# A change to a kernel

A Trainium2 kernel in raw Bass. Each change is traced through the code before it is run; then its result is given, and at the end why.

## The inputs

From the reference program:

~~~python
D_MODEL = 1024
BATCH = 1
SEQ = 512
DEPTH = 1
POOL_WINDOWS = (2, 4, 8, 16)
N_POOL_GROUPS = len(POOL_WINDOWS)
POOL_GROUP_DIM = D_MODEL // 8
POOL_WIDTH = N_POOL_GROUPS * POOL_GROUP_DIM
SSD_WIDTH = D_MODEL
SSD_HEAD_DIM = 64
SSD_HEADS = SSD_WIDTH // SSD_HEAD_DIM
SSD_GROUPS = 2
HEADS_PER_GROUP = SSD_HEADS // SSD_GROUPS
SSD_STATE = 128
SSD_CONV = 4
SSD_CHUNK = 128
CONV_DIM = SSD_WIDTH + 2 * SSD_GROUPS * SSD_STATE
MIX_WIDTH = POOL_WIDTH + SSD_WIDTH
IN_PROJ_DIM = POOL_WIDTH + SSD_WIDTH + CONV_DIM + SSD_HEADS
PEER_HEADS = 8
PEER_TOPK = 16
N_KEYS = 128
N_EXPERTS = N_KEYS * N_KEYS
D_KEY = 256
PEER_BLOCK = 128
N_MOD = 6
EPS = 1e-6
N_META = 16
CHUNK = 64
N_PAD = CHUNK - N_META
GLA_HEADS = 4
GLA_DK = 128
GLA_DV = 256
GLA_KEY = GLA_HEADS * GLA_DK
GLA_VAL = GLA_HEADS * GLA_DV
GATE_RANK = 16
GATE_TAU = 16.0
SSM_WIDTH = D_MODEL
SSM_GROUP = 16
SSM_GROUPS = SSM_WIDTH // SSM_GROUP
SSM_STATE = 64
D_FF = 4 * D_MODEL
Q_END = GLA_KEY
def setup_inputs(seed=0):
    out = dict(first_inputs(seed))
    for name, value in second_inputs(seed + 1).items():
        if name != "x":
            out[name + "_2"] = value
    return out
def setup_inputs(seed=0):
    import zlib
    import numpy as np
    out = dict(_drawn_inputs(seed))
    spreads = {}
    factors = {'norm_mix': 4.142,
     'norm_ffn': 4.466,
     'pool_b': 7.705,
     'conv_b': 4.951,
     'ssd_norm': 5.695,
     'a_re_2': 8.0,
     'b_re_2': 3.555,
     'b_im_2': 3.54,
     'c_re_2': 3.595,
     'c_im_2': 3.537,
     'b_glu_2': 4.681}
    for name, (base, spread) in spreads.items():
        noise = np.random.default_rng([zlib.crc32(name.encode()), seed]).standard_normal(out[name].shape)
        drawn = base * np.exp(spread * noise) if base else spread * noise
        out[name] = __import__('jax').numpy.asarray(drawn.astype(out[name].dtype))
    for name, factor in factors.items():
        out[name] = (out[name] * factor).astype(out[name].dtype)
    return out
~~~

## The kernel

This version passes the check below. Parts that the changes do not touch are left out, as marked.

~~~python
import numpy as np
from contextlib import ExitStack, contextmanager
import concourse.bass as bass
from concourse import mybir
F32 = mybir.dt.float32
F32R = mybir.dt.float32r
U32 = mybir.dt.uint32
ALU = mybir.AluOpType
ACT = mybir.ActivationFunctionType
AX = mybir.AxisListType
P = 128
D, T = 1024, 512
KT = D // P
EPS = 1e-6
POOL_G = 4
HEADS, HD = 16, 64
CH = 128
NCH = T // CH
PH, TOPK, NKEY = 8, 16, 128
SLOTS = PH * TOPK
META = 16
T2 = T + META
GLH, DV = 4, 256
GC = 64
GCH = [(0, META)] + [(META + GC * c, GC) for c in range(T // GC)]
S5G, S5H, S5N = 64, 16, 64
SB = 8
NB = T2 // SB
GP = P // S5H
ER = 4
EROUNDS = NKEY // ER
SPLIT_ORDER = [("d", 0), ("d", 1), ("u", 0), ("u", 1), ("d", 2), ("u", 2), ("d", 3), ("u", 3)]
CONST = {}
# ... lines 34 to 39 left out
NCONST = _at
PAR = {}
# ... lines 42 to 47 left out
NPAR = _at
TWO_PI = 2.0 * np.pi
MAGIC = 12582912.0
C1 = 6.28125
C2 = float(np.float32(TWO_PI - 6.28125))
PI_IN = 3.1415925
STAGES = {
# ... lines 55 to 58 left out
SPLIT = ("in2", "r2", "ogla", "glu", "out2", "ff1a", "ff2a", "ff1b", "ff2b")
NSLOT, SLOT = 4, 2048
SHARED = {
# ... lines 62 to 93 left out
PLACE = {}
# ... lines 95 to 97 left out
        assert _n not in PLACE
        PLACE[_n] = (_s, _at)
        _at += _w
class Sems:
    def __init__(self, nc, ctx):
        self.nc, self.ctx, self.made = nc, ctx, {}
    def __getitem__(self, name):
        name = PLACE.get(name, (name, 0))[0]
        if name not in self.made:
            self.made[name] = self.ctx.enter_context(self.nc.semaphore(name))
        return self.made[name]
    def base(self, name):
        return PLACE.get(name, (name, 0))[1]
FREE = "free"
class Turn:
    def __init__(self, eng, sems, own):
        self.eng, self.sems, self.own = eng, sems, own
        self.base, self.k, self.per, self.i = {}, {}, {}, None
    def do(self, ins, sem=None):
        if sem == FREE:
            return
        sem = sem or self.own
        later, sem = sem[0] == "~", sem.lstrip("~")
        ins.then_inc(self.sems[sem], 1)
        if self.i is None:
            self.base[sem] = self.base.get(sem, 0) + 1
            if later:
                return
            self.eng.wait_ge(self.sems[sem], self.sems.base(sem) + self.base[sem])
        else:
            self.k[sem] = self.k.get(sem, 0) + 1
            if later:
                return
            self.eng.wait_ge(self.sems[sem], self.i * self.per[sem] + (self.sems.base(sem) + self.base.get(sem, 0) + self.k[sem]))
    def wait(self, sem, value):
        self.eng.wait_ge(self.sems[sem], self.sems.base(sem) + value)
    @contextmanager
    def loop(self, n, **per):
        with self.eng.Fori(0, n) as i:
            self.i, self.per, self.k = i, per, {}
            yield i
            assert self.k == per, (self.k, per)
        self.i = None
        for sem, m in per.items():
            self.base[sem] = self.base.get(sem, 0) + m * n
def build(nc, io):
    ctx = ExitStack()
    with ctx:
        def sb(name, shape, dt=F32):
            return ctx.enter_context(nc.sbuf_tensor(name, shape, dt))
        S = Sems(nc, ctx)
        ARENA = 49408
        at = (nc.sbuf_base + 31) // 32 * 32
        A = nc.alloc_sbuf_tensor_at("arena", [P, ARENA], F32, offset=at)
        sb("fence", [P, ARENA + 8])
        PS = ctx.enter_context(nc.psum_tensor("psum", [P, 4096], F32))
        cst = sb("cst", [P, NCONST])
        par = sb("par", [P, NPAR])
        mod = sb("mod", [P, 48])
        gsc = sb("gsc", [P, 16])
        RS = sb("rs", [P, T2])
# ... lines 159 to 161 left out
        RING = 0
        X = NSLOT * SLOT
        XW = KT * T2
        H = X + XW
        R0 = H + XW
        def reg(off, n, parts=P):
            return A[0:parts, off:off + n]
        parts_r = {}
        def as_r(off, n, size, use="e"):
            for o in range(off, off + n, size):
                parts_r[use, o] = (size, nc.alloc_sbuf_tensor_at(f"{use}_r{o}", [P, size], F32R, offset=at + 4 * o))
        def rr(off, n, use="e"):
            o = max(o for w, o in parts_r if w == use and o <= off)
            assert off + n <= o + parts_r[use, o][0]
            return parts_r[use, o][1][:, off - o:off - o + n]
        def con(name, parts=P):
            a, w = CONST[name]
            return cst[0:parts, a:a + w]
        def pr(name, j=None):
            a, w = PAR[name]
            return par[:, a:a + w] if j is None else par[:, a + j:a + j + 1]
        def bank(b, w=512, parts=P):
            return PS[0:parts, b * 512:b * 512 + w]
        def pair(b, parts=P):
            return PS[0:parts, b * 1024:(b + 1) * 1024].rearrange("p (h x) -> p h x", h=2)[:, :, 0:T2 // 2]
        def halves(ap):
            return ap.rearrange("p (h x) -> p h x", h=2)
        def bc(ap, shape):
            return ap.broadcast_to(shape)
        ident = con("ident")
        ones = con("ones")
        causal = con("causal")
        XRAW = R0
        XRW = 4 + T
        CONV = XRAW + 12 * XRW
        Z = CONV + 12 * T
        YMIX = Z + 8 * T
        POOLU = YMIX + 12 * T
        PUW = 16 + T
        PTMP = POOLU + 4 * PUW
        SEL = PTMP + 2 * PUW
        XDTE = SEL + 2048
        CBM = XDTE + 3072
        assert CBM + 1024 <= ARENA
        XDT = XRAW
        MB_ = XRAW + 4096
        PWT = CBM + 1024
        assert PWT + 512 <= ARENA
        YTOK = POOLU
        HST = H
        BTOK = H + 3072
        ADA = POOLU
        CACT = YMIX
        DTB = YMIX + 4 * T
        QT = R0
        KEYS = QT + 16 * T
        SC = KEYS + 2048
        CAND = SC + 2048
        OH = CAND + 2048
        OH2 = OH + 2048
        PV = OH2 + 2048
        PUI = PV + 256
        PIF = PUI + 256
        TV = PIF + 256
        TU = TV + 128
        TF = TU + 3 * 128
        SELX = TF + 2 * 128
        GSTG = R0
        I1T, I2T, GT = X, X + T, X + 2 * T
        GB = 4
        OA, OB = RING + 4096, RING + 4096 + GB * 512
        YACC = R0
        GRING = YACC + 8 * T
        ACTB = GRING + ER * T
        WHI, WLO = ACTB + ER * T, ACTB + 2 * ER * T
        HHI = WLO + ER * T
        DHI, DLO = HHI + 8 * T, HHI + 8 * T + 2048
        UHI, ULO = DLO + 2048, DLO + 2048 + 4096
# ... lines 240 to 243 left out
        PROJ = R0
        PQ, PK, PVV, PU, PZG, PZS = (PROJ + T2 * n for n in (0, 4, 8, 16, 24, 32))
        TMP = PROJ + 40 * T2
        LA, DD, EE, QIN, KIN = (TMP + 4 * T2 * n for n in range(5))
        DEC = TMP + 20 * T2
        assert DEC + 36 <= ARENA
        KTOK, VTOK, ST, SM = DD, DD + 512, DD + 1536, LA
        RR = QIN
        UALL, YALL = PROJ, PROJ + 8 * T2
        Y8 = PROJ
        S5P = TMP
        WT, V9A, V9B, TT_, MSK = (S5P + 4096 + n for n in (0, 1152, 2304, 3456, 4480))
        WW, KALL = RING + 1024, RING + SLOT + 1024
        COS, SIN, SS, S2 = (S5P + 4096 + 5376 + 528 * n for n in range(4))
        RSX = COS
        assert S2 + 528 <= ARENA
        XN = H
        ANG, ANG2 = XN, XN + 528
        S5A = XN + 1056
        DT5, AR5, TH5, PH5, MG1, MG8, SN1, CS1, FR, FI = (S5A + 192 + 64 * n for n in range(10))
        BBP = S5A + 192 + 640
        LR, LI, LMG = BBP + 128, BBP + 128 + 576, RSX
        T5 = LI + 576
        assert T5 + 576 <= XN + XW
        FF, FFH = R0, R0 + 16 * T2
        ff = lambda m: (m % 4) * 4 * T2 + m // 4 * T2
        MO = R0 + 32 * T2
        XH1, XH2, XH3 = PZS, DD, R0 + 40 * T2
        for o_, size_, use_ in ((XN, T2, "l"), (XH3, T2, "l"), (XH1, T2, "p"), (XH2, XW, "p"), (PVV, T2, "p"),
                                (PU, T2, "p"), (PZG, T2, "p"), (FF, 4 * T2, "f")):
            as_r(o_, 32 * T2 if use_ == "f" else XW, size_, use_)
        for s_ in range(NSLOT):
            as_r(RING + s_ * SLOT + 1024, 1024, 1024, "l")
        MO2 = R0
        acol = small[:, 0:64]
        dtcol = small[:, 64:128]
        aend = small[:, 128:192]
        cdec = small[:, 192:256]
        eacs = small[:, 256:320]
        dtecol = small[:, 320:336]
        def wslot(s, kt, mcols=P):
            return reg(RING + s * SLOT, kt * mcols).rearrange("p (k m) -> p k m", k=kt)
# ... lines 286 to 299 left out
        def hi_lo(q):
            return RING + 2 * (q % 2) * SLOT + 1024, RING + (2 * (q % 2) + 1) * SLOT + 1024
        def load_split(sp, names):
            for name in names:
# ... lines 304 to 306 left out
                if first:
                    for s in range(NSLOT):
                        sp.dma_start(reg(RING + s * SLOT, 1024), src[s]).then_inc(S[f"w_in{s}"], 16)
                with sp.Fori(1 if first else 0, nt * parts // NSLOT) as i:
                    for s in range(NSLOT):
# ... lines 312 to 334 left out
        def rounds(i, m):
            return 0 if i is None else i * m
        def weights_hi(tn, name, i, v):
            parts = STAGES[name][2]
            s = v % NSLOT
            tn.wait(f"w_in{s}", rounds(i, 16 * parts) + 16 * (arr[name][s] + v // NSLOT + 1))
            tn.wait("unit_done", rounds(i, 4 * parts) + (units[name] + v - 1))
            tn.do(nc.scalar.activation(rr(hi_lo(v)[0], 1024, "l"), reg(RING + s * SLOT, 1024), ACT.Copy), "l_hi")
        def load_stage(sp, name):
# ... lines 344 to 347 left out
            if first:
                for s in range(NSLOT):
                    sp.dma_start(reg(RING + s * SLOT, n), src[s]).then_inc(S[f"w_in{s}"], 16)
            with sp.Fori(1 if first else 0, nt * parts // NSLOT) as i:
                for s in range(NSLOT):
# ... lines 353 to 372 left out
        def evacuate(tn, name, first, n, op, ahead=False):
            parts = STAGES[name][2]
            with tn.loop(n // 4, bank_free=4, **({"l_hi": 4} if ahead else {})) as i:
                for j in range(4):
                    tn.wait("unit_done", i * (4 * parts) + (units[name] + parts * (first + j + 1)))
                    op(j, i)
                    if ahead:
                        weights_hi(tn, name, i, first + j + 2)
        def ev(tn, name, first):
            tn.base["bank_free"] = 4 + tiles[name] + first
        def s5_count(i, u, m, c=0):
            return m * u + c if i is None else i * (2 * m) + (m * u + c)
        def s5_at(i, u, off, n):
            return A[:, off + n * u:off + n * (u + 1)] if i is None else A[:, bass.ds(i * (2 * n) + (off + n * u), n)]
        block = ctx.enter_context(nc.Block())
        @block.sync
        def _(sp):
            load_stage(sp, "in")
            load_stage(sp, "out")
            load_stage(sp, "query")
            def tile(src, i, r):
                return src[r] if i is None else src[bass.ds(i * ER + r, 1)].rearrange("o p n -> (o p) n")
            def load_down(i):
                for r in range(ER):
                    if i is not None:
                        sp.wait_ge(S["d_lo"], S.base("d_lo") + i * ER + (r - 3))
                    sp.dma_start(reg(RING + r * 1024, 1024), tile(io["down"], i, r)).then_inc(S[f"down_in{r}"], 16)
            def load_gates(i):
                for r in range(ER):
                    if i is not None:
                        sp.wait_ge(S["e_w"], S.base("e_w") + i * ER + (r - 3))
                    sp.dma_start(reg(GRING + r * T, T), tile(io["gates"], i, r)).then_inc(S[f"g_in{r}"], 16)
            def load_up(i):
                for r in range(ER):
                    if i is not None:
                        sp.wait_ge(S["u_lo"], S.base("u_lo") + i * ER + (r - 3))
                    sp.dma_start(reg(RING + 4096 + r * 1024, 1024), tile(io["up"], i, r)).then_inc(S[f"up_in{r}"], 16)
# ... lines 410 to 436 left out
        def _(pool):
            def alone(sem, value):
                pool.wait_ge(S["small_in"], 48)
                pool.wait_ge(S[sem], S.base(sem) + value)
# ... lines 441 to 470 left out
            def low(raw, hi, lo, ready, done, i, r):
                pool.wait_ge(S[ready], S.base(ready) + i * ER + (r + 1))
                nc.gpsimd.tensor_tensor(rr(lo, 1024), reg(raw, 1024), rr(hi, 1024).bitcast(F32), ALU.subtract)\
                    .then_inc(S[done], 1)
# ... lines 475 to 484 left out
            def lows(q, n):
                def one(i, q):
                    hi, lo = hi_lo(q)
                    pool.wait_ge(S["l_hi"], S.base("l_hi") + rounds(i, NSLOT) + (q + 1))
                    nc.gpsimd.tensor_tensor(rr(lo, 1024, "l"), reg(RING + q % NSLOT * SLOT, 1024),
                                            rr(hi, 1024, "l").bitcast(F32), ALU.subtract).then_inc(S["l_lo"], 1)
                if n >= NSLOT:
                    with pool.Fori(0, n // NSLOT) as i:
                        for s in range(NSLOT):
                            one(i, q + s)
                for s in range(n // NSLOT * NSLOT, n):
                    one(None, q + s)
# ... lines 497 to 513 left out
            for s in range(SB):
                pool.dma_start(yd[s], A[s * S5H:(s + 1) * S5H, YALL:YALL + S5G * NB]
                               .rearrange("p (g c) -> p g c", g=S5G)).then_inc(S["y_out"], 16)
            pool.wait_ge(S["y_out"], S.base("y_out") + 16 * SB)
            pool.dma_start(reg(Y8, 8 * T2).rearrange("p (t x) -> p t x", t=8),
                           io["y_d"].rearrange("t p x -> p t x")).then_inc(S["y8_in"], 16)
            lows(su["glu"], SPLITS - su["glu"])
            pool.wait_ge(S["fin"], S.base("fin") + 1)
            pool.dma_start(io["out"].rearrange("(k p) t -> p k t", p=P),
                           A[:, X:X + XW].rearrange("p (k t) -> p k t", k=KT)[:, :, META:T2]).then_inc(S["stored"], 16)
            pool.wait_ge(S["stored"], S.base("stored") + 16)
        @block.scalar
        def _(act):
# ... lines 527 to 529 left out
            def act_(out, in_, f, sem=None, **kw):
                do(sc.activation(out, in_, f, **kw), sem)
            def norm_root(out, src_bank, sem, scale=1.0 / D):
                act_(out, src_bank, ACT.Sqrt, sem, scale=scale, bias=EPS)
# ... lines 534 to 568 left out
            for h in range(HEADS):
                wait("seg", h + 1)
                m = reg(MB_ + (h % 2) * T, T)
                act_(m, m, ACT.Relu, scale=-1.0)
                act_(m, m, ACT.Exp, "dec_e", scale=-1.0)
            wait("yt_ready", 8)
            act_(reg(XRAW, 8 * T), reg(YMIX + 4 * T, 8 * T), ACT.Square, "sq2")
            wait("ss2", 1)
# ... lines 577 to 609 left out
                def gelu(r):
                    wait("e_u", i * ER + (r + 1))
                    wait("e_w", i * ER)
                    act_(reg(ACTB + r * T, T), bank(r), ACT.Gelu, "e_g")
# ... lines 614 to 656 left out
            def ev_u(j, i):
                dst = A[:, bass.ds(i * (4 * T2) + (PU + j * T2), T2)].rearrange("p (s c) -> p c s", s=SB)
                for h in range(2):
                    src = bank(2 * j + h, T2 // 2).rearrange("p (c s) -> p c s", s=SB)
                    act_(dst[:, h * NB // 2:(h + 1) * NB // 2, :], src, ACT.Copy, "bank_free" if h else None)
# ... lines 662 to 696 left out
            def s5_W():
                act_(reg(WW, 512), bank(0), ACT.Copy, "s5_W")
                act_(reg(WW + 512, 512), bank(1), ACT.Copy, "s5_W")
            def s5_part(i, u, more):
                wait("s5_Smm", s5_count(i, u, 1, 1))
                act_(halves(reg(SS, 528)), pair(3), ACT.Copy, "s5_S")
                wait("s5_Kmm", s5_count(i, u, 1, 1))
                wait("T_in", s5_count(i, u, 16 * SB))
                act_(reg(KALL, 512, 16), bank(2, 512, 16), ACT.Copy, "s5_K")
                act_(reg(KALL + 512, 512, 16), bank(3, 512, 16), ACT.Copy, "s5_K")
                wait("s5_ang", s5_count(i, u, 1, 1))
                act_(reg(SIN, 528), reg(ANG, 528), ACT.Sin, "s5_cs")
                act_(reg(COS, 528), reg(ANG2, 528), ACT.Sin, "s5_cs")
                if more:
                    wait("s5_Wmm", s5_count(i, u, 1, 2))
                    s5_W()
                wait("s5_ymm", s5_count(i, u, 1, 1))
                act_(halves(s5_at(i, u, YALL, 528)), pair(2), ACT.Copy, "s5_y")
# ... lines 715 to 745 left out
            def hidden(name, n=16):
                with tn.loop(n // 4, bank_free=4, l_hi=4) as i:
                    for j in range(4):
                        wait("unit_done", i * 4 + (units[name] + j + 1))
                        act_(halves(A[:, bass.ds(i * T2 + (FF + j * 4 * T2), T2)]), pair(j), ACT.Relu, "bank_free")
                        weights_hi(tn, name, i, j + 2)
# ... lines 752 to 773 left out
        def _(pe):
            mm = nc.tensor.matmul
            def w_(sem, v):
                pe.wait_ge(S[sem], S.base(sem) + v)
            def tok(off, w=T):
                return lambda k, c0, cw: A[:, off + k * w + c0:off + k * w + c0 + cw]
            def sumsq(src, n, w, out, sem, start=True):
                cols = [(0, w)] if w <= 512 else [(0, w // 2), (w // 2, w // 2)]
                for h, (c0, cw) in enumerate(cols):
                    for k in range(n):
                        last = mm(bank(out + h, cw), ones, reg(src + k * w + c0, cw), start=(k == 0), stop=(k == n - 1))
                last.then_inc(S[sem], 1)
            def drained(name):
                w_("bank_free", 4 + tiles[name] + STAGES[name][0])
            def T_(out, in_, n):
                return nc.tensor.transpose(out, in_, cst[0:n, 0:n])
            w_("small_in", 48)
            def ssd_diag(h):
                w_("mdec", h + 1)
                w_("xdt", 8)
                for c in range(NCH):
                    last = mm(bank(2 + c)[:, (h % 8) * HD:(h % 8 + 1) * HD], reg(MB_ + (h % 2) * T + c * CH, CH),
                              reg(XDT + c * 1024 + h * HD, HD), start=True, stop=True)
                last.then_inc(S["diag_mm"], 1)
# ... lines 798 to 877 left out
            def scores(tb):
                w_("sc_set", 4 * tb)
                for hh in range(16):
                    last = mm(bank(hh // 4)[:, (hh % 4) * P:(hh % 4 + 1) * P], reg(QT + hh * T + tb * P, P),
                              reg(KEYS + hh * P, P), start=True, stop=True)
                last.then_inc(S["sc_mm"], 1)
# ... lines 884 to 988 left out
            def s5_W():
                for g in range(GP):
                    last = T_(bank(g // 4)[:, (g % 4) * P:(g % 4 + 1) * P], reg(WT + g * P, P), P)
                last.then_inc(S["s5_Wmm"], 1)
            def s5_part(i, u, more):
                pe.wait_ge(S["s5_W"], S.base("s5_W") + s5_count(i, u, 2, 2))
                for g in range(GP):
                    uc = s5_at(i, u, UALL, GP * NB)[:, g * NB:(g + 1) * NB]
                    last = mm(bank(6 + g // 4)[:, (g % 4) * NB:(g % 4 + 1) * NB], reg(WW + g * P, P), uc,
                              start=True, stop=True)
                last.then_inc(S["s5_Smm"], 1)
                pe.wait_ge(S["s5_S"], S.base("s5_S") + s5_count(i, u, 1, 1))
                for h in range(2):
                    last = mm(bank(6 + h, 264), swap, reg(SS + h * 264, 264), start=True, stop=True)
                last.then_inc(S["s5_Zmm"], 1)
                v9 = (V9A, V9B)[u % 2]
                pe.wait_ge(S["s5_V9"], S.base("s5_V9") + s5_count(i, u, 1, 1))
                for g in range(GP):
                    last = mm(bank(2 + g // 4, 512, 16)[:, (g % 4) * P:(g % 4 + 1) * P], reg(BBP + g * 16, 16),
                              reg(v9 + g * 144, P), start=True, stop=True)
                last.then_inc(S["s5_Kmm"], 1)
                pe.wait_ge(S["s5_w"], S.base("s5_w") + s5_count(i, u, 1, 1))
                for h in range(2):
                    last = mm(bank(6 + h, 264), swap, reg(S2 + h * 264, 264), start=True, stop=True)
                last.then_inc(S["s5_Zmm"], 1)
                if more:
                    pe.wait_ge(S["s5_WT"], S.base("s5_WT") + s5_count(i, u, 1, 2))
                    s5_W()
                pe.wait_ge(S["s5_y"], S.base("s5_y") + s5_count(i, u, 1))
                pe.wait_ge(S["s5_H"], S.base("s5_H") + s5_count(i, u, 1, 1))
                pe.wait_ge(S["T_in"], S.base("T_in") + s5_count(i, u, 16 * SB, 16 * SB))
                for g in range(GP):
                    o = bank(4 + g // 4)[:, (g % 4) * NB:(g % 4 + 1) * NB]
                    uc = s5_at(i, u, UALL, GP * NB)[:, g * NB:(g + 1) * NB]
                    mm(o, reg(TT_ + g * P, P), uc, start=True, stop=False)
                    last = mm(o[:, 1:NB], reg(v9 + g * 144 + 16, P), reg(SS + g * NB, NB - 1), start=False, stop=True)
                last.then_inc(S["s5_ymm"], 1)
# ... lines 1026 to 1053 left out
        def _(dve):
# ... lines 1055 to 1057 left out
            def tt(out, a, b, op, sem=None):
                do(v.tensor_tensor(out, a, b, op), sem)
            def ts(out, a, s1, s2, op0, op1=None, sem=None):
                do(v.tensor_scalar(out, a, s1, s2, op0, op1) if op1 is not None else
                   v.tensor_scalar(out, a, s1, s2, op0), sem)
            def stt(out, a, s, b, op0, op1, sem=None):
                do(v.scalar_tensor_tensor(out, a, s, b, op0, op1), sem)
            def three(off, a, b=None):
                return reg(off, a * b).rearrange("p (a b) -> p a b", a=a)
            v.memset(tick[:, 0:1], 0.0).then_inc(S["bank_free"], 4)
            v.memset(tick[:, 1:2], 0.0).then_inc(S["g_mm"], GB)
            v.memset(tick[:, 2:3], 0.0).then_inc(S["g_evac"], GB)
            v.memset(tick[:, 3:4], 0.0).then_inc(S["e_acc"], 4)
            tn.base["e_acc"] = 4
            for m in range(12):
# ... lines 1073 to 1075 left out
            def mod_row(n):
                wait(f"ada_in{n % 8}", 16 * (n // 8 + 1))
                do(v.tensor_tensor_reduce(out=reg(CACT + 1024, D), in0=reg(ADA + (n % 8) * 1024, D), in1=reg(CACT, D),
                                          scale=1.0, scalar=0.0, op0=ALU.mult, op1=ALU.add,
                                          accum_out=mod[:, n:n + 1]), "mod_done")
            for n in range(16):
                mod_row(n)
            b_ada = pr("b_ada")
            tt(mod[:, 0:16], mod[:, 0:16], b_ada[:, 0:16], ALU.add)
            stt(gsc[:, 0:8], mod[:, 8:16], 1.0, pr("norm_mix"), ALU.add, ALU.mult)
            wait("rt1", 1)
            do(v.reciprocal(RS[:, 0:T], RS[:, 0:T]))
            wait("ss1", 1)
            def modulated(out, src, shift0, sem):
                for k in range(KT):
                    stt(reg(out + k * T, T), reg(src + k * T, T), gsc[:, k:k + 1], RS[:, 0:T], ALU.mult, ALU.mult)
                    ts(reg(out + k * T, T), reg(out + k * T, T), mod[:, shift0 + k:shift0 + k + 1], None, ALU.add,
                       sem=sem)
            modulated(H, X, 0, "h_ready")
            for n in range(16, 48):
                mod_row(n)
            tt(mod[:, 16:48], mod[:, 16:48], b_ada[:, 16:48], ALU.add)
            for m in range(4):
                do(v.memset(reg(POOLU + m * PUW, 16), 0.0))
            for m in range(2):
                do(v.memset(reg(PTMP + m * PUW, 16), 0.0))
            for m in range(12):
                wait("bank_free", 4 + tiles["in"] + m + 1)
                cw = PAR["conv_w"][0] + 4 * m
                src = XRAW + m * XRW + 1
                out = reg(CONV + m * T, T)
                ts(out, reg(src, T), par[:, cw:cw + 1], None, ALU.mult)
                for k in range(1, 4):
                    stt(out, reg(src + k, T), par[:, cw + k:cw + k + 1], out, ALU.mult, ALU.add,
# ... lines 1110 to 1139 left out
            stt(dt_, dtx, 0.0, dacs, ALU.max, ALU.add)
            ts(small[0:16, 324:325], small[0:16, 323:324], -1.0, None, ALU.mult)
            ts(dtx, dt_, small[0:16, 324:325], None, ALU.mult)
            do(v.tensor_tensor_scan(dacs, con("mask128", 16), dtx, 0.0, ALU.mult, ALU.add), "acs")
            ends = dacs.rearrange("p (c l) -> p c l", c=NCH)[:, :, CH - 1:CH].rearrange("p c o -> p (c o)")
            tt(small[0:16, 0:64].rearrange("p (h c) -> p h c", h=16),
               bc(cst[0:16, 0:16].unsqueeze(2), [16, 16, NCH]), bc(ends.unsqueeze(1), [16, 16, NCH]), ALU.mult, "aend_x")
            wait("acol_mm", 1)
            do(v.tensor_copy(small[:, 0:192], bank(6)[:, 0:192]), "acol_set")
            def cols(ap16, w):
                return bc(ap16.unsqueeze(2), [P, ap16.shape[1], w])
            for c in range(NCH):
                for b in range(2):
                    wait("xs_mm", 2 * c + b + 1)
                    tt(reg(XDT + c * 1024 + b * 512, 512).rearrange("p (h d) -> p h d", h=8),
                       bank(b).rearrange("p (h d) -> p h d", h=8),
                       cols(dtcol[:, c * 16 + b * 8:c * 16 + b * 8 + 8], HD), ALU.mult, "xdt")
            ae = aend.rearrange("p (h c) -> p h c", h=16)
            for c in range(3):
                tt(dtecol, ae[:, :, c:c + 1].rearrange("p h c -> p (h c)"), acol[:, c * 16:(c + 1) * 16], ALU.subtract,
                   "dte_x")
                wait("dte", c + 1)
                tt(reg(XDTE + c * 1024, 1024).rearrange("p (h d) -> p h d", h=16),
                   reg(XDT + c * 1024, 1024).rearrange("p (h d) -> p h d", h=16), cols(dtecol, HD), ALU.mult, "xdte")
            for g in range(2):
                wait("cb_mm", g + 1)
                tt(three(CBM + g * 512, 4, P), bank(2 + g).rearrange("p (c l) -> p c l", c=4),
                   bc(causal.unsqueeze(1), [P, 4, P]), ALU.mult, "cbm")
            wait("cdec", 1)
            cd = cdec.rearrange("p (h c) -> p h c", h=16)
            for c in range(3):
                for g in range(2):
                    wait("st_mm", 2 * c + g + 1)
                    hs = reg(HST + c * 1024 + g * 512, 512)
                    if c == 0:
                        do(v.tensor_copy(hs, bank(4 + g)), "hst")
                    else:
                        dk = cd[:, g * 8:(g + 1) * 8, c:c + 1].rearrange("p h c -> p (h c)")
                        tt(hs.rearrange("p (h d) -> p h d", h=8),
                           reg(HST + (c - 1) * 1024 + g * 512, 512).rearrange("p (h d) -> p h d", h=8),
                           cols(dk, HD), ALU.mult)
                        tt(hs, hs, bank(4 + g), ALU.add, "hst")
            ac3 = acol.rearrange("p (c h) -> p c h", c=4)
            wait("eacs", 1)
            for g in range(2):
                for h in range(8 * g, 8 * g + 9):
                    if h < 8 * g + 8:
                        wait("row_mm", h + 1)
                        if h >= 2:
                            wait("diag_mm", h - 1)
                        m = reg(MB_ + (h % 2) * T, T).rearrange("p (c l) -> p c l", c=4)
                        tt(m, bank(h % 2).rearrange("p (c l) -> p c l", c=4),
                           bc(ac3[:, :, h:h + 1], [P, 4, P]), ALU.subtract, "seg")
                    if h > 8 * g:
                        wait("dec_e", h)
                        m = reg(MB_ + ((h - 1) % 2) * T, T)
                        tt(m, m, reg(CBM + g * 512, 512), ALU.mult, "mdec")
                wait("diag_mm", 8 * (g + 1))
                for c in range(NCH):
                    y = reg(YTOK + c * 512, 512)
                    if c == 0:
                        if g:
                            wait("yt_mm", 4)
                        do(v.tensor_copy(y, bank(2)), "ytok")
                    else:
                        wait("yoff_mm", 3 * g + c)
                        tt(y.rearrange("p (h d) -> p h d", h=8), bank(6).rearrange("p (h d) -> p h d", h=8),
                           cols(eacs[:, c * 16 + 8 * g:c * 16 + 8 * g + 8], HD), ALU.mult, "yoff")
                        tt(y, y, bank(2 + c), ALU.add, "ytok")
                for m in range(4):
                    k = 4 * g + m
                    wait("yt_mm", k + 1)
                    y = reg(YMIX + (4 + k) * T, T)
                    stt(y, reg(CONV + k * T, T), pr("d_skip", k), bank(m % 2), ALU.mult, ALU.add)
                    tt(y, y, reg(Z + k * T, T), ALU.mult, "yt_ready")
            wait("rt2", 1)
            do(v.reciprocal(RS[:, 0:T], RS[:, 0:T]))
            for k in range(KT):
                y = reg(YMIX + (4 + k) * T, T)
                stt(y, y, pr("ssd_norm", k), RS[:, 0:T], ALU.mult, ALU.mult, "~ymix" if k < 7 else "ymix")
            for g in range(POOL_G):
                wait("pool_mm", g + 1)
                ts(reg(YMIX + g * T, T), bank(2 * (g % 2)), pr("pool_b", g), pr("pool_scale", g), ALU.add, ALU.mult,
                   "pool_out")
            ev(tn, "out", 0)
            evacuate(tn, "out", 0, 8, lambda j, i: stt(
                A[:, bass.ds(i * (4 * T) + (X + j * T), T)], bank(2 * j), mod[:, bass.ds(i * 4 + (16 + j), 1)],
                A[:, bass.ds(i * (4 * T) + (X + j * T), T)], ALU.mult, ALU.add, "bank_free"))
            do(v.memset(tick[:, 4:5], 0.0), "x1_ready")
            stt(gsc[:, 0:8], mod[:, 32:40], 1.0, pr("norm_ffn"), ALU.add, ALU.mult)
            wait("rt3", 1)
            do(v.reciprocal(RS[:, 0:T], RS[:, 0:T]))
            modulated(H, X, 24, "h2_ready")
            def top16(rows, vals, idx, sem):
                def each(f, sem=None):
                    for n, s in enumerate(rows):
                        v0, v1 = reg(vals + n * 16, 8), reg(vals + n * 16 + 8, 8)
                        u0, u1 = (reg(idx + n * 16 + m, 8).bitcast(U32) for m in (0, 8))
                        do(f(s, v0, v1, u0, u1), sem if n == len(rows) - 1 else FREE)
                each(lambda s, v0, v1, u0, u1: v.max(v0, s))
                each(lambda s, v0, v1, u0, u1: v.max_index(u0, v0, s))
                each(lambda s, v0, v1, u0, u1: v.match_replace(s, v0, s, -3.0e38))
                each(lambda s, v0, v1, u0, u1: v.max(v1, s))
                each(lambda s, v0, v1, u0, u1: v.max_index(u1, v1, s), sem)
# ... lines 1244 to 1288 left out
            for k in range(0, 8 * T, 2 * T):
                do(v.tensor_copy(rr(HHI + k, 2 * T), reg(H + k, 2 * T)))
                tt(rr(H + k, 2 * T), reg(H + k, 2 * T), rr(HHI + k, 2 * T).bitcast(F32), ALU.subtract,
                   "hsplit" if k == 6 * T else FREE)
            do(v.memset(reg(YACC, 8 * T), 0.0))
            with tn.loop(EROUNDS, dve_own=2 * ER, e_w=ER, e_acc=8) as i:
                for r in range(ER):
                    wait(f"g_in{r}", i * 16 + 16)
                    wait("e_g", i * ER + (r + 1))
                    if r == 0:
                        wait("e_y", i * 8)
                    a_ = reg(ACTB + r * T, T)
                    tt(a_, a_, reg(GRING + r * T, T), ALU.mult)
                    do(v.tensor_copy(rr(WHI + r * T, T), a_))
                    tt(rr(WLO + r * T, T), a_, rr(WHI + r * T, T).bitcast(F32), ALU.subtract, "e_w")
                for d in range(KT):
                    wait("e_y", i * 8 + (d + 1))
                    tt(reg(YACC + d * T, T), reg(YACC + d * T, T), bank(4 + d % 4), ALU.add, "e_acc")
            wait("unspilled", 16)
            for k in range(KT):
                y = reg(YACC + k * T, T)
                stt(y, y, mod[:, 40 + k:41 + k], reg(X + k * T, T), ALU.mult, ALU.add,
                    "~xf_ready" if k < 7 else "xf_ready")
            wait("rt4", 1)
            do(v.reciprocal(RS[:, 0:T], RS[:, 0:T]))
            for k in range(KT):
                stt(reg(X + k * T2 + META, T), reg(YACC + k * T, T), pr("norm_final", k), RS[:, 0:T], ALU.mult, ALU.mult,
                    "~h2in" if k < 7 else "h2in")
            def norm2(src, gname, sem, rt, out=XN):
                wait(rt, 1)
                do(v.reciprocal(RS[:, 0:T2], RS[:, 0:T2]))
                for k in range(KT):
                    stt(reg(out + k * T2, T2), reg(src + k * T2, T2), pr(gname, k), RS[:, 0:T2], ALU.mult, ALU.mult,
                        ("~" + sem if k < 7 else sem) if sem else (FREE if k < 7 else None))
            wait("meta_in", 16)
            norm2(X, "g_mix_pre", "xn_ready", "rt5")
            def in_parts(src, hi, sem, use="p", use_hi="l", before=None):
                for k in range(KT):
                    do(v.tensor_copy(rr(hi + k * T2, T2, use_hi), reg(src + k * T2, T2)), FREE if k < 7 else None)
                if before:
                    wait(before, 1)
                for k in range(KT):
                    tt(rr(src + k * T2, T2, use), reg(src + k * T2, T2), rr(hi + k * T2, T2, use_hi).bitcast(F32),
                       ALU.subtract, FREE if k < 7 else sem)
# ... lines 1333 to 1403 left out
            do(v.memset(reg(TT_, 1024), 0.0), "ogla_out")
            def reduced(x, t, n):
                ts(t, x, 1.0 / TWO_PI, MAGIC, ALU.mult, ALU.add)
                ts(t, t, MAGIC, None, ALU.subtract)
                stt(x, t, -C1, x, ALU.mult, ALU.add)
                stt(x, t, -C2, x, ALU.mult, ALU.add)
                ts(x, x, -PI_IN, PI_IN, ALU.max, ALU.min)
# ... lines 1411 to 1454 left out
            PB, QB, PC, QC = (S5P + 1024 * n for n in range(4))
# ... lines 1456 to 1461 left out
            tt(b3(V9A), b3(QB), f3(FI), ALU.mult)
            tt(b3(PB), b3(PB), f3(FR), ALU.mult)
            tt(b3(QB), b3(QB), f3(FR), ALU.mult)
            tt(reg(PB, 1024), reg(PB, 1024), reg(V9A, 1024), ALU.add)
            tt(reg(QB, 1024), reg(QB, 1024), reg(WT, 1024), ALU.subtract)
            def outer(out, l, b, n, sem=None):
                for g in range(GP):
                    tt(out[:, g], bc(l[:, g, 0:n].unsqueeze(2), [P, n, S5H]), bc(b[:, g, :].unsqueeze(1), [P, n, S5H]),
                       ALU.mult, sem if g == GP - 1 else FREE)
            def part(i, u, off, n):
                return s5_at(i, u, off, n).rearrange("p (g h) -> p g h", g=GP)
            def gsh(off, n):
                return reg(off, n * P).rearrange("p (g s h) -> p g s h", g=GP, s=n)
            def s5_WT(i, u):
                tmp = (V9A, V9B)[u % 2]
                outer(gsh(WT, SB), part(i, u, LR, 72), part(i, u, PB, 128), SB)
                outer(gsh(tmp, SB), part(i, u, LI, 72), part(i, u, QB, 128), SB)
                tt(reg(WT, 1024), reg(WT, 1024), reg(tmp, 1024), ALU.add, "s5_WT")
            def s5_tables(i, u):
                v9 = (V9A, V9B)[u % 2]
                wait("s5_Wmm", s5_count(i, u, 1, 1))
                outer(gsh(v9, SB + 1), part(i, u, LR, 72), part(i, u, PC, 128), SB + 1, FREE)
                do(v.tensor_copy(reg(BBP, 128), s5_at(i, u, PB, 128)), FREE)
                outer(gsh(WT, SB + 1), part(i, u, LI, 72), part(i, u, QC, 128), SB + 1)
                tt(reg(v9, 1152), reg(v9, 1152), reg(WT, 1152), ALU.add, "s5_V9")
                tt(three(ANG, GP, NB), bc(con("cidx").unsqueeze(1), [P, GP, NB]),
                   bc(s5_at(i, u, PH5, 8).unsqueeze(2), [P, GP, NB]), ALU.mult)
                ts(reg(ANG2, 528), reg(ANG, 528), np.pi / 2, None, ALU.add)
                reduced(reg(ANG, 528), reg(T5, 528), 528)
                reduced(reg(ANG2, 528), reg(T5, 528), 528)
                do(v.memset(tick[:, 4:5], 0.0), "s5_ang")
                tt(three(MSK, GP, NB), bc(con("cmask").unsqueeze(1), [P, GP, NB]),
                   bc(s5_at(i, u, MG8, 8).unsqueeze(2), [P, GP, NB]), ALU.mult)
            def s5_part(i, u, more):
                wait("s5_cs", s5_count(i, u, 2, 2))
                wait("s5_S", s5_count(i, u, 1, 1))
                wait("s5_Zmm", s5_count(i, u, 2, 1))
                tt(reg(SS, 528), reg(SS, 528), reg(COS, 528), ALU.mult, FREE)
                tt(halves(reg(S2, 528)), halves(reg(SIN, 528)), pair(3), ALU.mult)
                tt(reg(SS, 528), reg(SS, 528), reg(S2, 528), ALU.add)
                do(v.tensor_tensor_scan(reg(S2, 528), reg(MSK, 528), reg(SS, 528), 0.0, ALU.mult, ALU.add), "s5_w")
                if more:
                    s5_WT(i, u + 1)
                wait("s5_Zmm", s5_count(i, u, 2, 2))
                tt(reg(SS, 528), reg(S2, 528), reg(COS, 528), ALU.mult, FREE)
                tt(halves(reg(T5, 528)), halves(reg(SIN, 528)), pair(3), ALU.mult)
                tt(reg(SS, 528), reg(SS, 528), reg(T5, 528), ALU.subtract, "s5_H")
                if more:
                    s5_tables(i, u + 1)
            s5_WT(None, 0)
            s5_tables(None, 0)
            with tn.loop(3, dve_own=38, s5_WT=2, s5_ang=2, s5_V9=2, s5_w=2, s5_H=2) as i:
                s5_part(i, 0, True)
                s5_part(i, 1, True)
            s5_part(None, 6, True)
            s5_part(None, 7, False)
            wait("y8_in", 16)
            for m in range(8):
                y = reg(Y8 + m * T2, T2)
                stt(y, reg(PU + m * T2, T2), pr("d_skip_2", m), y, ALU.mult, ALU.add, "~s5_out")
            wait("gs", 8)
            in_parts(PU, XH3, "gs_split")
            wait("bank_free", 4 + tiles["glu"] + 16)
            tt(reg(Y8, XW), reg(Y8, XW), reg(YALL, XW), ALU.mult)
            tt(reg(Y8, XW), reg(Y8, XW), reg(PZS, XW), ALU.mult)
            tt(reg(PZG, XW), reg(PZG, XW), reg(Y8, XW), ALU.add)
            in_parts(PZG, XH3, "mixed")
            def residual(src, gname, rt, sem):
                wait(rt, 1)
                do(v.reciprocal(RS[:, 0:T2], RS[:, 0:T2]))
                for k in range(KT):
                    s = reg(src + k * T2, T2)
                    stt(s, s, pr(gname, k), RS[:, 0:T2], ALU.mult, ALU.mult, FREE if k < 7 else None)
                for k in range(KT):
                    tt(reg(X + k * T2, T2), reg(X + k * T2, T2), reg(src + k * T2, T2), ALU.add, "~" + sem if k < 7 else sem)
# ... lines 1537 to 1550 left out
            def add_mo(j, i):
                o = halves(A[:, bass.ds(i * (4 * T2) + (MO + j * T2), T2)])
                tt(o, o, pair(j), ALU.add, "bank_free")
# ... lines 1554 to 1560 left out
    def put(name, a):
        o, w = CONST[name]
        c[:, o:o + w] = a
# ... lines 1564 to 1586 left out
def tiled(w, kt=8):
    K, M = w.shape
    return np.ascontiguousarray(w.reshape(K // (kt * P), kt, P, M // P, P).transpose(3, 0, 2, 1, 4)
                                .reshape(M // P * (K // (kt * P)), P, kt * P))
def feat(v):
    return v.reshape(-1, P).T
def kernel(**inp):
# ... lines 1594 to 1646 left out
    io = {n: nc.dram_tensor(f"in_{n}", a.shape, F32, kind="ExternalInput").ap() for n, a in arr.items()}
    io["out"] = nc.dram_tensor("out_0", (D, T), F32, kind="ExternalOutput").ap()
    for n, shape in (("gates", (NKEY, P, T)), ("spill", (P, KT * T)), ("u_d", (8, P, T2)), ("y_d", (8, P, T2))):
        io[n] = nc.dram_tensor(f"scratch_{n}", shape, F32, kind="Internal").ap()
# ... lines 1651 to 1654 left out
~~~

## The check

Each version is built for the chip and then run in the instruction-level simulator with its race detector on. The run must end, and the outputs must be finite and agree with the reference within bounds. A version can fail by a data race, a semaphore race, a deadlock, NaN or inf, wrong values, a read of memory that it has not written, or a refusal by the build. The simulator fills memory that was never written with NaN and refuses most reads of bytes that still belong to an earlier tile. The race detector takes semaphore waits and drains, with what follows from them, as order. Queue order serves between TensorE's matmuls and transposes, except in the row-tile case below; on another engine it does not order a compute instruction's write after an earlier compute instruction's read, whatever the distance. It also counts as data races, when nothing orders them, two engines on one PSUM bank and 32-partition quadrant, reads included; two matmuls from different row tiles of one tiling mode into one bank and quadrant; and two Pool instructions in which different Q7 cores both read or both write the same 16 partitions, the cores being counted from each operand's start partition. A wait on an engine's compute instruction covers its earlier compute instructions. Most reads of SBUF or PSUM bytes last written under another tensor's name are refused, padding included.

## Change 1, to the kernel above

~~~diff
--- before.py
+++ after.py
@@ -264,7 +264,7 @@
         BBP = S5A + 192 + 640
         LR, LI, LMG = BBP + 128, BBP + 128 + 576, RSX
         T5 = LI + 576
-        assert T5 + 576 <= XN + XW
+        assert T5 + 1056 <= XN + XW and ANG2 == ANG + 528
         FF, FFH = R0, R0 + 16 * T2
         ff = lambda m: (m % 4) * 4 * T2 + m // 4 * T2
         MO = R0 + 32 * T2
@@ -1088,9 +1088,13 @@
             wait("ss1", 1)
             def modulated(out, src, shift0, sem):
                 for k in range(KT):
-                    stt(reg(out + k * T, T), reg(src + k * T, T), gsc[:, k:k + 1], RS[:, 0:T], ALU.mult, ALU.mult)
-                    ts(reg(out + k * T, T), reg(out + k * T, T), mod[:, shift0 + k:shift0 + k + 1], None, ALU.add,
-                       sem=sem)
+                    stt(reg(out + k * T, T), reg(src + k * T, T), gsc[:, k:k + 1], RS[:, 0:T], ALU.mult, ALU.mult,
+                        FREE if k % 2 == 0 else None)
+                    if k % 2 == 0:
+                        continue
+                    for k in (k - 1, k):
+                        ts(reg(out + k * T, T), reg(out + k * T, T), mod[:, shift0 + k:shift0 + k + 1], None, ALU.add,
+                           sem=sem if k == 7 else "~" + sem)
             modulated(H, X, 0, "h_ready")
             for n in range(16, 48):
                 mod_row(n)
@@ -1153,7 +1157,7 @@
                     wait("xs_mm", 2 * c + b + 1)
                     tt(reg(XDT + c * 1024 + b * 512, 512).rearrange("p (h d) -> p h d", h=8),
                        bank(b).rearrange("p (h d) -> p h d", h=8),
-                       cols(dtcol[:, c * 16 + b * 8:c * 16 + b * 8 + 8], HD), ALU.mult, "xdt")
+                       cols(dtcol[:, c * 16 + b * 8:c * 16 + b * 8 + 8], HD), ALU.mult, "~xdt" if 2 * c + b < 7 else "xdt")
             ae = aend.rearrange("p (h c) -> p h c", h=16)
             for c in range(3):
                 tt(dtecol, ae[:, :, c:c + 1].rearrange("p h c -> p (h c)"), acol[:, c * 16:(c + 1) * 16], ALU.subtract,
@@ -1164,7 +1168,7 @@
             for g in range(2):
                 wait("cb_mm", g + 1)
                 tt(three(CBM + g * 512, 4, P), bank(2 + g).rearrange("p (c l) -> p c l", c=4),
-                   bc(causal.unsqueeze(1), [P, 4, P]), ALU.mult, "cbm")
+                   bc(causal.unsqueeze(1), [P, 4, P]), ALU.mult, "~cbm")
             wait("cdec", 1)
             cd = cdec.rearrange("p (h c) -> p h c", h=16)
             for c in range(3):
@@ -1189,29 +1193,29 @@
                             wait("diag_mm", h - 1)
                         m = reg(MB_ + (h % 2) * T, T).rearrange("p (c l) -> p c l", c=4)
                         tt(m, bank(h % 2).rearrange("p (c l) -> p c l", c=4),
-                           bc(ac3[:, :, h:h + 1], [P, 4, P]), ALU.subtract, "seg")
+                           bc(ac3[:, :, h:h + 1], [P, 4, P]), ALU.subtract, "~seg")
                     if h > 8 * g:
                         wait("dec_e", h)
                         m = reg(MB_ + ((h - 1) % 2) * T, T)
-                        tt(m, m, reg(CBM + g * 512, 512), ALU.mult, "mdec")
+                        tt(m, m, reg(CBM + g * 512, 512), ALU.mult, "~mdec")
                 wait("diag_mm", 8 * (g + 1))
                 for c in range(NCH):
                     y = reg(YTOK + c * 512, 512)
                     if c == 0:
                         if g:
                             wait("yt_mm", 4)
-                        do(v.tensor_copy(y, bank(2)), "ytok")
+                        do(v.tensor_copy(y, bank(2)), "~ytok")
                     else:
                         wait("yoff_mm", 3 * g + c)
                         tt(y.rearrange("p (h d) -> p h d", h=8), bank(6).rearrange("p (h d) -> p h d", h=8),
                            cols(eacs[:, c * 16 + 8 * g:c * 16 + 8 * g + 8], HD), ALU.mult, "yoff")
-                        tt(y, y, bank(2 + c), ALU.add, "ytok")
+                        tt(y, y, bank(2 + c), ALU.add, "~ytok")
                 for m in range(4):
                     k = 4 * g + m
                     wait("yt_mm", k + 1)
                     y = reg(YMIX + (4 + k) * T, T)
                     stt(y, reg(CONV + k * T, T), pr("d_skip", k), bank(m % 2), ALU.mult, ALU.add)
-                    tt(y, y, reg(Z + k * T, T), ALU.mult, "yt_ready")
+                    tt(y, y, reg(Z + k * T, T), ALU.mult, "~yt_ready" if k < 7 else "yt_ready")
             wait("rt2", 1)
             do(v.reciprocal(RS[:, 0:T], RS[:, 0:T]))
             for k in range(KT):
@@ -1303,7 +1307,7 @@
                     tt(rr(WLO + r * T, T), a_, rr(WHI + r * T, T).bitcast(F32), ALU.subtract, "e_w")
                 for d in range(KT):
                     wait("e_y", i * 8 + (d + 1))
-                    tt(reg(YACC + d * T, T), reg(YACC + d * T, T), bank(4 + d % 4), ALU.add, "e_acc")
+                    tt(reg(YACC + d * T, T), reg(YACC + d * T, T), bank(4 + d % 4), ALU.add, "~e_acc" if d < 7 else "e_acc")
             wait("unspilled", 16)
             for k in range(KT):
                 y = reg(YACC + k * T, T)
@@ -1474,7 +1478,7 @@
                 return reg(off, n * P).rearrange("p (g s h) -> p g s h", g=GP, s=n)
             def s5_WT(i, u):
                 tmp = (V9A, V9B)[u % 2]
-                outer(gsh(WT, SB), part(i, u, LR, 72), part(i, u, PB, 128), SB)
+                outer(gsh(WT, SB), part(i, u, LR, 72), part(i, u, PB, 128), SB, FREE)
                 outer(gsh(tmp, SB), part(i, u, LI, 72), part(i, u, QB, 128), SB)
                 tt(reg(WT, 1024), reg(WT, 1024), reg(tmp, 1024), ALU.add, "s5_WT")
             def s5_tables(i, u):
@@ -1487,8 +1491,7 @@
                 tt(three(ANG, GP, NB), bc(con("cidx").unsqueeze(1), [P, GP, NB]),
                    bc(s5_at(i, u, PH5, 8).unsqueeze(2), [P, GP, NB]), ALU.mult)
                 ts(reg(ANG2, 528), reg(ANG, 528), np.pi / 2, None, ALU.add)
-                reduced(reg(ANG, 528), reg(T5, 528), 528)
-                reduced(reg(ANG2, 528), reg(T5, 528), 528)
+                reduced(reg(ANG, 1056), reg(T5, 1056), 1056)
                 do(v.memset(tick[:, 4:5], 0.0), "s5_ang")
                 tt(three(MSK, GP, NB), bc(con("cmask").unsqueeze(1), [P, GP, NB]),
                    bc(s5_at(i, u, MG8, 8).unsqueeze(2), [P, GP, NB]), ALU.mult)
@@ -1510,7 +1513,7 @@
                     s5_tables(i, u + 1)
             s5_WT(None, 0)
             s5_tables(None, 0)
-            with tn.loop(3, dve_own=38, s5_WT=2, s5_ang=2, s5_V9=2, s5_w=2, s5_H=2) as i:
+            with tn.loop(3, dve_own=26, s5_WT=2, s5_ang=2, s5_V9=2, s5_w=2, s5_H=2) as i:
                 s5_part(i, 0, True)
                 s5_part(i, 1, True)
             s5_part(None, 6, True)
~~~

### Trace

1. The hunks, in order.
 - The layout assert now asks `T5 + 1056 <= XN + XW and ANG2 == ANG + 528`.
 - `modulated` pairs its rows in H: the even `stt` is FREE, the odd one waits, then two `ts` follow, with only k = 7 waiting on `h_ready`/`h2_ready`.
 - `xdt`: seven of its eight increments lose the wait (XDT, banks 0-1).
 - `cbm`, `seg`, `mdec`, `ytok` lose every wait of the Vector engine on itself (CBM, MB_, YTOK, banks 0-5); `yt_ready` keeps only k = 7.
 - `e_acc` waits only at d = 7 (YACC, banks 4-7).
 - The first `outer` of `s5_WT` becomes FREE (WT).
 - `reduced` runs once over 1056 columns of ANG and T5, and `dve_own` goes from 38 to 26.

2. Layout. ANG = XN, ANG2 = XN+528, S5A = XN+1056, BBP = S5A+832 = XN+1888. LR = XN+2016, LI = XN+2592, T5 = XN+3168. T5+1056 = XN+4224, and XW = 8·528 = 4224. Equality holds, so the assert passes and T5 stops exactly at R0.

3. Who else holds the new half XN+3696..4224? That is row 7 of XN; the old T5 (576 wide) already reached 48 columns into it. The first instruction of `reduced`, `ts(t, x, ...)`, writes all 1056 columns under the arena name before any read, so the alias named `l_r...` leaves nothing stale to be read. Earlier readers of row 7 as a matmul operand sit partly in omitted lines. The printed layout already places S5 arrays over rows 0 to 6 and the head of row 7, so an earlier reader of the XN rows must be finished before that setup. No printed array lies above T5. In the S5 loop T5's other users are `tt(halves(reg(T5, 528)), ...)` and the subtract after it that raises `s5_H`, each followed by its own wait.

4. Does the wide `reduced` cover written data? `tt(three(ANG, GP, NB), ...)` fills 8·66 = 528 columns and waits; `ts(reg(ANG2, 528), ...)` fills the next 528 and waits. Each of the five instructions of `reduced` waits through `do`, so the chain through x and t is ordered. The memset that raises `s5_ang` follows. ScalarE's Sin reads of the earlier ANG and ANG2 ended before `wait("s5_cs", s5_count(i, u, 2, 2))`, at the head of the part that rebuilds them.

5. The loop's count. Per `s5_part` with `more`, own waits now are: S2 product and SS sum 2, second `outer` of `s5_WT` 1, T5 product 1, the WT `outer` in `s5_tables` 1, ANG and ANG2 2, `reduced` 5, MSK 1. That is 13, twice 26. Formerly 13 + 1 + 5 = 19, twice 38. `assert self.k == per` holds, and the base afterwards grows by 78, matching the increments really made.

6. Is WT complete when `tt(reg(WT, 1024), reg(WT, 1024), reg(tmp, 1024), ...)` reads it? The last group of the second `outer` raises `dve_own` and is waited for; a wait covers the engine's earlier instructions, the FREE ones included. The two outers write WT and tmp, which are disjoint (WT is 1152 wide), and read LR, PB, LI, QB. tmp was last read by TensorE in `s5_ymm` of part u-1; that precedes `s5_Smm` and the first `s5_Zmm` of part u in TensorE order, and the Vector engine waits for that Zmm. WT's previous TensorE read was closed by `wait("s5_Wmm", ...)`.

7. `modulated`: the inner `for k in (k - 1, k)` forms its tuple first, and the outer range resets k afterwards. Trip k = 0: FREE stt, continue. k = 1: stt, wait, which covers row 0's stt; then ts rows 0 and 1. Rows 2 and 3 touch other columns. At k = 7 the eighth increment is waited for. Each row still gives one increment, in row order and after its ts, so a consumer's count keeps its meaning. The second call is the same on `h2_ready`.

8. `xdt`: eight writes to disjoint 512-column blocks, `2 * c + b` = 0..7; the eighth waits, before XDTE reads XDT. TensorE's refill of banks 0-1 sits in omitted lines, but increments still happen when each read completes.

9. `cbm`: can `mdec` read CBM too early? Between them lies `do(v.tensor_copy(hs, bank(4 + g)), "hst")`, whose wait covers both earlier cbm instructions. Banks 2-3, read by cbm, are next overwritten in print by `ssd_diag(0)`, which waits for `mdec` 1, a later Vector instruction.

10. `seg`/`mdec`, by hand.
 - h = 0: seg writes MB_0. h = 1: seg writes MB_1; `wait("dec_e", 1)` follows ScalarE's `wait("seg", 1)`, so mdec(0) finds MB_0 finished.
 - h = 2: seg rewrites MB_0 after `wait("diag_mm", 1)`; TensorE reached that only after `w_("mdec", h + 1)` = 1. This orders mdec(0)'s read and write, as well as the matmul's read, before the rewrite.
 - h = 7: diag_mm 6, covering heads 0..5, so MB_1's user, head 5, is done. The trip h = 8 of g = 0 does only mdec(7).
 - g = 1, h = 8: `wait("diag_mm", 8)` has already passed; MB_0 is free. h = 15 needs 14, covering head 13. The chain replaces the dropped waits at each reuse.

11. `ytok`. c = 0 copies bank 2 to block 0. c = 1: the product waits on `yoff`, then the in-place sum is issued without a wait; c = 2 touches another block. Could `ssd_diag(8)` overwrite banks 2-5 while those sums read? It waits for `mdec` 9, issued after every ytok of g = 0, so the wait covers them. YTOK's reuse in g = 1 follows `wait("yt_mm", 4)`. TensorE's own wait before transposing YTOK is omitted, but the increments it can wait on still mark completion.

12. `yt_ready`: the stt into y waits by itself before the tt multiplies y by Z. Neighbouring k are other rows. k = 7 waits, and ScalarE's `wait("yt_ready", 8)` precedes Square. The later ymix stt follows the covered wait.

13. `e_acc`: first trip, base 4: d = 0..6 count 5..11 unwaited, d = 7 waits for 12. A middle trip, i = 16, waits for 16·8 + 4 + 8 = 140; the last, i = 31, for 260. k reaches 8, matching `e_acc=8`. YACC rows are distinct inside a trip, and the d = 7 wait orders them before the next trip. Before the first trip the memset of YACC waits.

14. Semaphore sharing: SHARED is omitted, so base offsets cannot be checked. No count per name changes. Every unwaited increment is covered by a later wait of the Vector engine: hst for cbm, `diag_mm` for the seg/mdec chain, yoff and `yt_ready` for ytok.

15. Weighing: no fault follows from the printed lines. The riskiest access is seg(h) rewriting MB_ over an unwaited mdec(h-2), closed by `wait("diag_mm", h - 1)` together with `w_("mdec", h + 1)`. Next is T5's longer extent, which fits to the column. The remaining doubt lies in omitted users of row 7 of XN and in shared semaphores. The forecast is a pass.

Verdict before the run: it passes the check (chance of passing: 88 in 100).

### Result

The version passed the check.

## Why change 1 passed

A near version failed with a data race:

~~~text
RaceCondition: Single-core race (core 0)
READ(arena_49) without proper synchronization with prior op WRITE(arena_49) which is DVE instruction #1945, but this READ is only synchronized with DVE instructions through #1944.
Prior Instruction I-9473 : DVE TensorTensor wait:S[pe_4]>=R[DVE_tmp_9470] out=[dt.float32@arena_49_set+18688:[[49408, 128], [1, 512]]] in=[dt.float32@arena_49_set+18688:[[49408, 128], [1, 512]], dt.float32@psum_set+2048:[[4096, 128], [1, 512]]] op=AluOpType.add  update:S[e_acc]++1
[cut]
~~~

From that version to this one:

~~~diff
--- before.py
+++ after.py
@@ -1308,5 +1308,5 @@
                 for d in range(KT):
                     wait("e_y", i * 8 + (d + 1))
-                    tt(reg(YACC + d * T, T), reg(YACC + d * T, T), bank(4 + d % 4), ALU.add, "~e_acc")
+                    tt(reg(YACC + d * T, T), reg(YACC + d * T, T), bank(4 + d % 4), ALU.add, "~e_acc" if d < 7 else "e_acc")
             wait("unspilled", 16)
             for k in range(KT):
~~~

The place most easily broken is the accumulation into `YACC` and its next reader. The rule, from the Trainium skill's Vector engine page and the check: issue order does not make a same-engine read-after-write safe. The kept wait at `"~e_acc" if d < 7 else "e_acc"` covers all eight sums of a trip.

The near version had `"~e_acc"` for every d. Its message names a write at column 18688. `YACC = R0` is 8192 + 4224 + 4224 = 16640, so this is 16640 + 4·512, row d = 4, and PSUM column 2048 is bank 4. The reader is cut from the message. A next trip's sums are already ordered by the waits on `e_w` and on the engine's own counter, so it is likely `stt(y, y, mod[:, 40 + k:41 + k], ...)` after the last trip, at k = 4. `wait("unspilled", 16)` does not count these sums.

Rows 0 to 3 fit "through #1944": banks 4 to 7 are reused for d = 4 to 7, so a TensorE wait on `e_acc`, in lines left out, would carry their order back through `e_y`. Nothing does that for rows 4 to 7 of the last trip except the wait at d = 7.

The trace in hindsight. The forecast was right. Step 13 decided this place: it counted 12, 140 and 260 correctly and saw that d = 7 waits. It named the next trip as the protected reader, which the `e_w` waits protect as well, and did not name the `stt` after the loop, the one read that hangs on this wait. One sentence of step 14 is false: "No count per name changes" overlooks `dve_own`, which step 5 itself lowers from 38 to 26 per trip of the S5 loop and which each call of `modulated` lowers by four; `Turn` recounts it as the code is built, so its waits still match. The other steps hold against the printed lines. The pass settles, for the simulator, the doubts of steps 8, 11, 14 and 15 about left-out lines and shared semaphores. The chip was not run; seven Vector instructions lie between the d = 4 sum and the k = 4 read.

To carry over. When self-waits are thinned inside a loop, follow the last trip's writes to the first reader after the loop: waits that recur in each trip, or that pass through another engine's bank reuse, may not cover them.
